# A change to a kernel

A Trainium2 kernel in raw Bass. Each change is traced through the code before it is run; then its result is given, and at the end why.

## The inputs

From the reference program:

~~~python
D_MODEL = 2048
BATCH = 1
SEQ = 256
DEPTH = 1
D_CONV = D_MODEL // 2
CONV_WIDTH = 3
N_HEADS = 16
N_KV_HEADS = 4
HEAD_DIM = 64
D_ATTN = N_HEADS * HEAD_DIM
D_KV = N_KV_HEADS * HEAD_DIM
WINDOW = 128
BLOCK = 128
ROPE_THETA = 10000.0
N_BRANCH = 2
D_FF = 5632
EPS = 1e-6
SPLIT_SIZES = (D_CONV, D_CONV, D_CONV, D_ATTN, D_KV, D_KV, D_MODEL, D_MODEL)
SPLIT_POINTS = tuple(int(p) for p in np.cumsum(SPLIT_SIZES)[:-1])
D_IN_PROJ = int(sum(SPLIT_SIZES))
D_MIX = D_MODEL
CONV_CH = D_MIX // 2
N_Q_HEADS = (D_MIX - CONV_CH) // HEAD_DIM
N_KV_HEADS_2 = 2
GQA_GROUP = N_Q_HEADS // N_KV_HEADS_2
ATTN_CH = N_Q_HEADS * HEAD_DIM
KV_CH = N_KV_HEADS_2 * HEAD_DIM
IN_COLS = 2 * CONV_CH + ATTN_CH + 2 * KV_CH
CONV_K = 31
ROT_DIM = HEAD_DIM // 4
ROPE_THETA_2 = 500000.0
N_KEYS = 128
N_EXPERTS = N_KEYS * N_KEYS
PEER_HEADS = 8
PEER_KEY_DIM = 256
PEER_HALF = PEER_KEY_DIM // 2
PEER_TOPK = 16
PEER_CHUNK = 128
_drawn_inputs = setup_inputs
def setup_inputs(seed=0):
    out = dict(first_inputs(seed))
    for name, value in second_inputs(seed + 1).items():
        if name != "x":
            out[name + "_2"] = value
    return out
def setup_inputs(seed=0):
    import zlib
    import numpy as np
    out = dict(_drawn_inputs(seed))
    spreads = {}
    factors = {'b_gate': 4.656,
     'sink_logits': 8.0,
     'norm1_g_2': 2.89,
     'conv_ln_g_2': 13.504,
     'conv_ln_b_2': 13.058,
     'q_norm_g_2': 7.602,
     'k_norm_g_2': 8.0,
     'attn_sinks_2': 164.902,
     'conv_dw_b_2': 6.001,
     'norm2_g_2': 5.788}
    for name, (base, spread) in spreads.items():
        noise = np.random.default_rng([zlib.crc32(name.encode()), seed]).standard_normal(out[name].shape)
        drawn = base * np.exp(spread * noise) if base else spread * noise
        out[name] = __import__('jax').numpy.asarray(drawn.astype(out[name].dtype))
    for name, factor in factors.items():
        out[name] = (out[name] * factor).astype(out[name].dtype)
    return out
~~~

## The kernel

This version passes the check below. Parts that the changes do not touch are left out, as marked.

~~~python
from contextlib import ExitStack
import numpy as np
import concourse.bass as bass
from concourse import mybir
F32 = mybir.dt.float32
F32R = mybir.dt.float32r
I32 = mybir.dt.int32
U32 = mybir.dt.uint32
ALU = mybir.AluOpType
ACT = mybir.ActivationFunctionType
AX = mybir.AxisListType
D = 2048
S = 256
EPS = 1e-6
NRAW = 5
NHI = 4
LOOK = 3
CONSTS = {}
PARAMS = {}
def _columns(table, sizes):
    at = 0
    for name, n in sizes:
        table[name] = (at, n)
# ... lines 24 to 30 stand in the diff
    c = np.zeros((128, N_CONST), np.float32)
    def put(name, a):
        at, n = CONSTS[name]
        c[:, at:at + n] = np.asarray(a, np.float32).reshape(128, n)
    put("ident", np.eye(128))
    put("mean", np.full((128, 128), 1.0 / 1024))
    q = np.arange(256).reshape(2, 128).T[:, :, None]
    k = np.arange(256)[None, None, :]
    put("mask1", np.where(np.abs(k - q) <= 128, 0.0, -1e30))
    put("mask2", np.where((k <= q) & (q - k < 128), 0.0, -1e30))
    inv = np.float32(10000.0) ** (-np.arange(32, dtype=np.float32) / np.float32(32))
    ang = (q.astype(np.float32) * inv[None, None, :]).astype(np.float32)
    put("cos", np.concatenate([np.cos(ang), np.cos(ang)], -1))
# ... lines 44 to 50 stand in the diff
        self.sem, self.n, self.queue, self.passed = sem, 0, [], {}
    def wait(self, *marks):
        for m in marks:
            if m is None:
                continue
            if isinstance(m, list):
                self.wait(*m)
                continue
            sem, value = m
            if self.passed.get(id(sem), 0) < value:
                self.passed[id(sem)] = value
                self.queue.append(lambda e, sem=sem, value=value: e.wait_ge(sem, value))
    def do(self, fn, *marks):
        self.wait(*marks)
        self.n += 1
        self.queue.append(lambda e: fn(e).then_inc(self.sem, 1))
        return (self.sem, self.n)
    def dma(self, fn, landing, *marks):
        self.wait(*marks)
        landing[1] += 16
        self.queue.append(lambda e: fn(e).then_inc(landing[0], 16))
        return (landing[0], landing[1])
    def run(self, e):
        for step in self.queue:
            step(e)
# ... lines 76 to 79 left out
def _program(nc, a, out, ctx):
    def sem(name):
        return ctx.enter_context(nc.semaphore(name))
    PE, DV, AC, PO, SP = [Engine(sem("s_" + n)) for n in ("pe", "dve", "act", "pool", "sp")]
    base = [16640]
    def at(name, shape, dt=F32, offset=None):
        size = 4 * int(np.prod(shape[1:]))
        if offset is None:
            offset = base[0]
            base[0] += (size + 31) // 32 * 32
            assert base[0] <= 229344, (name, base[0])
        return nc.alloc_sbuf_tensor_at(name, shape, dt, offset=offset)
    CONST = at("CONST", [128, N_CONST])
    PAR = at("PAR", [128, N_PARAM])
    SINK = at("SINK", [128, 2, 16])
    QKG = at("QKG", [128, 2, 64])
    SM = at("SM", [128, 256])
    ROT = at("ROT", [128, 12, 16])
# ... lines 98 to 105 stand in the diff
    XH = at("XH", [128, 16, S], F32R)
    XL = at("XL", [128, 16, S], F32R)
    FH = at("FH", [128, 16, S], F32R)
    FL = at("FL", [128, 16, S], F32R)
    arena = base[0]
    def over(name, shape, where, dt=F32):
        return at(name, shape, dt, offset=arena + where)
    K = 1024
    QT = over("QT", [128, 8, S], 0)
    KT = over("KT", [128, 4, S], 8 * K)
    V1 = over("V1", [128, 2, 256], 12 * K)
    GA = over("GA", [128, 16, S], 14 * K)
    GT = over("GT", [128, 4, S], 30 * K)
    AV = [over(f"AV{i}", [128, 4, S], 4 * K * i) for i in range(2)]
    GV = [over(f"GV{i}", [128, 4, S], 8 * K + 4 * K * i) for i in range(2)]
    GB1 = over("GB1", [128, D], 16 * K)
    QT2 = QT
    KT2 = over("KT2", [128, 2, S], 8 * K)
    V2 = over("V2", [128, 2, 128], 10 * K)
    PT2 = over("PT2", [128, 2, 16, 128], 11 * K)
    Z2 = over("Z2", [128, 2, 1280], 11 * K)
    KD2 = over("KD2", [128, 2, 2, 128], 21 * K)
    HP = over("HP", [128, 8, 286], 27 * K)
    SG = over("SG", [128, 4, S], 36 * K)
    SUB = over("SUB", [128, 2, 16, 128], 0)
    KEYT = over("KEYT", [128, 16, 128], 16 * K)
    QH = [over(f"QH{i}", [128, 4, S], 24 * K + 4 * K * i) for i in range(2)]
# ... lines 133 to 142 stand in the diff
    def const(name):
        o, n = CONSTS[name]
        return CONST[:, o:o + n]
    def par(name, i, n=1):
        o, _ = PARAMS[name]
        return PAR[:, o + i:o + i + n]
    ident = const("ident")
    def landing(name):
        return [sem(name), 0]
    l_x = landing("l_x")
    l_xt = [landing(f"l_x{t}") for t in range(2)]
# ... lines 154 to 160 stand in the diff
    m_x = [SP.dma(lambda e, t=t: e.dma_start(RES[:, t, :], xin[:, t, :]), l_xt[t]) for t in range(2)]
    m_const = SP.dma(lambda e: e.dma_start(CONST[:], a["consts"]), l_const)
    m_gb = SP.dma(lambda e: e.dma_start(GB[:], rows(a["norms"][0])), l_gb)
    m_par = PO.dma(lambda e: e.dma_start(PAR[:], a["params"]), l_par)
    for dst, src in ((SINK[:, 0, :], rows(a["sinks"][0])), (SINK[:, 1, :], rows(a["sinks"][1])),
                     (QKG[:, 0, :], rows(a["qkg"][0])), (QKG[:, 1, :], rows(a["qkg"][1])),
                     (POSI[:], a["pos"])):
        m_small = PO.dma(lambda e, dst=dst, src=src: e.dma_start(dst, src), l_small)
    units = []
    def add_units(name, groups, width=512):
        w = a[name]
        for g in groups:
            for u in range(w.shape[1]):
                units.append((w[g, u], 2 * width))
    add_units("w_in", [6, 7, 8, 2, 4, 0, 3, 5, 1, 9, 10, 11, 12])
    add_units("w_out_a", range(4))
    for g in range(4):
        add_units("w_in", [13 + g])
        add_units("w_o_attn", [g])
    add_units("w_mix_out", range(4))
    thirds = [range(0, 4), range(4, 8), range(8, 11)]
    for th in thirds:
        for q in th:
            add_units("ffn_w_up", [q, 11 + q])
        for g in range(4):
            for u in range(2 * th[0], 2 * th[-1] + 2):
                units.append((a["ffn_w_down"][g, u], 1024))
    add_units("w_in_2q", [0, 1])
    add_units("w_in_2kv", [0], 256)
    add_units("w_in_2c", [2, 0, 3, 1])
    for u0 in (4, 0):
# ... lines 192 to 198 stand in the diff
            while len(landed) <= min(i + NRAW - 1, len(units) - 1):
                j = len(landed)
                free = [hi_done[j - NRAW], lo_done[j - NRAW]] if j >= NRAW else None
                src, w = units[j]
                landed.append(SP.dma(lambda e, j=j, src=src, w=w: e.dma_start(RAW[:, j % NRAW, 0:w], src),
                                     l_raw[j % NRAW], free))
            w = units[i][1]
# ... lines 206 to 212 stand in the diff
    rate = [1]
    def advance(gens):
        while gens:
            try:
                next(gens[0])
                return
            except StopIteration:
                gens.pop(0)
    def step():
        advance(evacuations)
        for _ in range(rate[0]):
            advance(background)
    def settle():
        while evacuations:
            advance(evacuations)
    def flush():
        settle()
        while background:
            advance(background)
    groups = [0]
    acc_free = [None, None]
    def product(by_token, nk, xh, xl, ready, k0=0, width=512):
        pair = groups[0] % 2
        groups[0] += 1
        banks = [bank(2 * pair), bank(2 * pair + 1)]
        for u in range(nk // 2):
            if u == 3:
                settle()
            i = len(mm_done)
            prepare(i + LOOK)
            hi = HI[:, i % NHI, 0:2 * width].rearrange("p (k n) -> p k n", k=2)
            lo = LO[:, i % NHI, 0:2 * width].rearrange("p (k n) -> p k n", k=2)
            first, last = u == 0, u == nk // 2 - 1
            def fn(e, u=u, hi=hi, lo=lo, first=first, last=last):
                if by_token:
                    for t in range(2):
                        o = banks[t][:, 0:width]
                        for k in range(2):
                            x, y = (z[:, k0 + 2 * u + k, 128 * t:128 * t + 128] for z in (xh, xl))
                            f, l = first and k == 0, last and k == 1
                            e.matmul(o, x, hi[:, k, :], start=f, stop=False, skip_group_check=True)
                            e.matmul(o, x, lo[:, k, :], start=False, stop=False, skip_group_check=True)
                            m = e.matmul(o, y, hi[:, k, :], start=False, stop=l, skip_group_check=True)
                    return m
                for c in range(width // 128):
                    o = banks[c // 2][:, 256 * (c % 2):256 * (c % 2) + 256]
                    for k in range(2):
                        x, y = (z[:, k0 + 2 * u + k, :] for z in (xh, xl))
                        h, w = (z[:, k, 128 * c:128 * c + 128] for z in (hi, lo))
                        f, l = first and k == 0 and c % 2 == 0, last and k == 1 and c % 2 == 1
                        e.matmul(o, h, x, start=f, stop=False, skip_group_check=True)
                        e.matmul(o, h, y, start=False, stop=False, skip_group_check=True)
                        m = e.matmul(o, w, x, start=False, stop=l, skip_group_check=True)
                return m
            mm_done.append(PE.do(fn, hi_done[i], lo_done[i], acc_free[pair] if first else None,
                                 ready(k0 + 2 * u + 1)))
            step()
        return pair, banks, mm_done[-1]
    t_next = [0]
    t_free = [None] * 4
    def spare():
        i = t_next[0] % 4
        t_next[0] += 1
        return i, bank(4 + i), t_free[i]
    def rstd(ss, inv_n, v, y, m):
        m1 = DV.do(lambda e: e.tensor_scalar(v, ss, inv_n, EPS, ALU.mult, ALU.add), m)
        m2 = DV.do(lambda e: e.reciprocal(y, v), m1)
        m3 = AC.do(lambda e: e.activation(y, y, ACT.Sqrt), m2)
        m4 = DV.do(lambda e: e.tensor_tensor(ss, y, y, ALU.mult), m3)
        m5 = DV.do(lambda e: e.tensor_tensor(ss, ss, v, ALU.mult), m4)
        m6 = DV.do(lambda e: e.tensor_scalar(ss, ss, -0.5, 1.5, ALU.mult, ALU.add), m5)
        return DV.do(lambda e: e.tensor_tensor(y, y, ss, ALU.mult), m6)
# ... lines 285 to 300 left out
    def normed(parts, gb, m_g, free):
        y, m_y = scale_of(parts, m_ssq[0])
        m_un, marks, reads = {}, [], []
# ... lines 304 to 307 left out
        for q in range(4):
# ... lines 309 to 311 left out
            for t in range(2):
                i, b, fr = spare()
                def fn(e, q=q, t=t, b=b):
                    for j in range(4):
                        c = 128 * (4 * q + j)
                        m = e.transpose(b[:, 128 * j:128 * j + 128], UN[:, t, c:c + 128], ident)
                    return m
                m = PE.do(fn, m_un[q, t], fr, m_const)
                src = b.rearrange("p (k s) -> p k s", k=4)
# ... lines 321 to 328 left out
    def split(dh, dl, src, *m):
        mh = AC.do(lambda e: e.activation(dh, src, ACT.Copy), *m)
        ml = DV.do(lambda e: e.tensor_tensor(dl, src, dh.bitcast(F32), ALU.subtract), mh, *m)
        return [mh, ml]
    def two(b):
        return b.rearrange("p (c s) -> p c s", c=2)
    def attention(nkv, q_tok, k_tok, v_tok, qt_, kt_, sc, pt, mask, sink, at0, m_in, res_box):
        per = 8 // nkv
        m_q, m_k = [], []
        for t in range(2):
            for g in range(2):
                i, b, fr = spare()
                def fn(e, t=t, g=g, b=b):
                    for j in range(4):
                        c = 128 * (4 * g + j)
                        m = e.transpose(b[:, 128 * j:128 * j + 128], q_tok[:, t, c:c + 128], ident)
                    return m
# ... lines 346 to 351 left out
            i, b, fr = spare()
            def fn(e, t=t, b=b):
                for j in range(nkv):
                    m = e.transpose(b[:, 128 * j:128 * j + 128], k_tok[:, t, j, :], ident)
                return m
# ... lines 357 to 364 left out
        for qt in range(2):
            m_s = []
            for hh in range(4):
                for r in range(2):
                    i, b, fr = spare()
                    def fn(e, hh=hh, r=r, b=b, qt=qt):
                        for j in range(2):
                            h = 2 * hh + j
                            m = e.matmul(b[:, 256 * j:256 * j + 256],
                                         qt_[64 * r:64 * r + 64, h, 128 * qt:128 * qt + 128],
                                         kt_[64 * r:64 * r + 64, h // per, :], start=True, stop=True,
                                         skip_group_check=True)
                        return m
# ... lines 378 to 407 left out
            for g in range(4):
                for kb in range(2):
                    i, b, fr = spare()
                    def fn(e, g=g, kb=kb, b=b):
                        for j in range(4):
                            m = e.transpose(b[:, 128 * j:128 * j + 128], sc[:, 4 * g + j, 128 * kb:128 * kb + 128],
                                            ident)
                        return m
                    m = PE.do(fn, fr, m_n[g])
                    d = pt[:, kb, 4 * g:4 * g + 4, :]
                    src = b.rearrange("p (k s) -> p k s", k=4)
# ... lines 419 to 426 left out
            for half in range(2):
                i, b, fr = spare()
                def fn(e, half=half, b=b):
                    for h0 in range(4 * half, 4 * half + 4, per):
                        kv = h0 // per
                        c = 128 * (h0 - 4 * half)
                        for r in range(2):
                            for kb in range(2):
                                rhs = pt[:, kb, 2 * h0:2 * h0 + 2 * per, :].rearrange(
                                    "p (h r) s -> p r h s", r=2)[:, r]
                                m = e.matmul(b[64 * r:64 * r + 64, c:c + 128 * per],
                                             v_tok[:, kb, 64 * kv:64 * kv + 64], rhs,
                                             start=kb == 0, stop=kb == 1, skip_group_check=True)
                    return m
# ... lines 441 to 451 left out
    x_ready, m_un, m_un_read = normed(1, GB, m_gb, None)
# ... lines 453 to 459 left out
    def rope(dst, src, t, nh, m):
# ... lines 461 to 463 left out
        before = m_rope[-1] if m_rope else None
        m1 = DV.do(lambda e: e.tensor_tensor(dst, src, c, ALU.mult), m, m_un_read)
        m2 = DV.do(lambda e: e.tensor_tensor(w[:, :, 0:32], src[:, :, 32:64],
                                             s[:, :, 0:32].to_broadcast([128, nh, 32]), ALU.mult), before)
        m3 = DV.do(lambda e: e.tensor_tensor(w[:, :, 32:64], src[:, :, 0:32],
# ... lines 469 to 471 left out
    for g in range(2):
        pair, banks, m = product(True, 16, XH, XL, x_ready)
        free = []
        for t in range(2):
            r, _ = rope(q_tok[:, t, 512 * g:512 * g + 512].rearrange("p (h d) -> p h d", d=64),
                        banks[t].rearrange("p (h d) -> p h d", d=64), t, 8, m)
            free.append(r)
        acc_free[pair] = free
    pair, banks, m = product(True, 16, XH, XL, x_ready)
    free = []
    for t in range(2):
        r, w = rope(k_tok[:, t, :, 0:64], banks[t][:, 0:256].rearrange("p (h d) -> p h d", d=64), t, 4, m)
        m_rope.append(DV.do(lambda e, t=t: e.tensor_copy(k_tok[:, t, :, 64:128], k_tok[:, t, :, 0:64]), w))
        free += [r, AC.do(lambda e, t=t, b=banks[t]: e.activation(V1[:, t, :], b[:, 256:512], ACT.Copy), m, r)]
    acc_free[pair] = free
# ... lines 487 to 491 left out
    CT = GB[:, 0:1024].rearrange("p (c s) -> p c s", c=4)
    PR = GB[:, 1024:2048].rearrange("p (c s) -> p c s", c=4)
# ... lines 494 to 500 left out
    for half in range(2):
        pair, banks, m = product(False, 16, XH, XL, x_ready)
        acc_free[pair] = m_ct = [AC.do(lambda e, i=i, b=banks[i]: e.activation(CT[:, 2 * i:2 * i + 2, :], two(b),
                                                                              ACT.Copy), m, m_y) for i in range(2)]
        pair, banks, m = product(False, 16, XH, XL, x_ready)
        acc_free[pair] = m_pr = [DV.do(lambda e, i=i, b=banks[i]: e.tensor_tensor(
            PR[:, 2 * i:2 * i + 2, :], two(b), CT[:, 2 * i:2 * i + 2, :], ALU.mult), m, m_ct, m_y) for i in range(2)]
        m_cv = []
        for c in range(4):
            ct = 4 * half + c
            m1 = AC.do(lambda e, c=c, ct=ct: e.activation(CT[:, c, :], PR[:, c, :], ACT.Copy,
                                                          scale=par("cw1", 3 * ct + 1)), m_pr, m_par)
            m_cv.append(taps(CT[:, c, :], PR[:, c, :], "cw1", ct, m1))
        pair, banks, m = product(False, 16, XH, XL, x_ready)
        acc_free[pair] = m_b = [DV.do(lambda e, i=i, b=banks[i]: e.tensor_tensor(
            CT[:, 2 * i:2 * i + 2, :], two(b), CT[:, 2 * i:2 * i + 2, :], ALU.mult), m, m_cv) for i in range(2)]
# ... lines 517 to 526 left out
        pair, banks, m = product(False, 16, XH, XL, x_ready)
        acc_free[pair] = gate(GA[:, 4 * g:4 * g + 4, :], g, banks, m, 0)
# ... lines 529 to 531 left out
        pair, banks, m = product(False, 8, FH, FL, lambda k: y_conv[(k - 8) // 4], k0=8)
        acc_free[pair] = [DV.do(lambda e, i=i, b=banks[i], d=GA[:, 4 * g + 2 * i:4 * g + 2 * i + 2, :]:
                                e.tensor_tensor(d, two(b), d, ALU.mult), m, m_ga[g]) for i in range(2)]
# ... lines 535 to 538 left out
    for g in range(4):
        pair, banks, m = product(False, 16, XH, XL, x_ready)
        m_g = gate(GT[:], g, banks, m, 16, m_gt)
        acc_free[pair] = m_g
# ... lines 543 to 547 left out
        pair, banks, m = product(False, 8, FH, FL, lambda k: [box1[0], box1[1]])
# ... lines 549 to 551 left out
        acc_free[pair] = m_1
        d = GA[:, 4 * g:4 * g + 4, :]
        m_gt = DV.do(lambda e, d=d: e.tensor_tensor(d, d, GT[:], ALU.add), m_1, m_ya[g])
# ... lines 555 to 561 left out
    def residual(banks, m, g, last, *more):
        marks = []
        for t in range(2):
            d = RES[:, t, 512 * g:512 * g + 512]
            r = DV.do(lambda e, d=d, b=banks[t]: e.tensor_tensor(d, b, d, ALU.add), m, *more)
            marks.append(r)
            if last:
                squares(d, t, g, UN[:, t, 512 * g:512 * g + 512], r, un_free)
        return marks
    for g in range(4):
        pair, banks, m = product(True, 16, XH, XL, lambda k: mix_ready[k // 4])
        acc_free[pair] = residual(banks, m, g, True, m_x)
    m_x_read = mm_done[-1]
    x_ready, m_un, m_un_read = normed(4, GB, m_gb, m_x_read)
# ... lines 576 to 578 left out
    def centred(pair, dst, banks, c0, m, free, then):
        marks = []
        acc_free[pair] = marks
        for b in range(2):
            srcs = [(c, two(banks[b])[:, c % 2, :]) for c in (2 * b, 2 * b + 1)]
            for c, src in srcs:
                m1 = AC.do(lambda e, c=c, src=src: e.activation(dst[:, c, :], src, ACT.Identity,
# ... lines 586 to 591 left out
    m_down = m_y_read
    n_ff = 0
    for n, th in enumerate(thirds):
        act_ready = []
# ... lines 596 to 612 left out
        m_down = mm_done[-1]
# ... lines 614 to 620 left out
    x_ready, m_un, m_un_read = normed(4, GB1, m_gb1, m_x_read)
# ... lines 622 to 629 left out
        m = DV.do(lambda e, t=t: e.tensor_scalar(rot[0][:, t, :], const("invf"), SM[:, 14 + t:15 + t], None,
                                                 ALU.mult), m, m_const)
# ... lines 632 to 641 left out
    PI_ = 3.1415925
    m1 = DV.do(lambda e: e.tensor_scalar(rot[0], rot[0], PI_, -PI_, ALU.min, ALU.max), m)
    m2 = DV.do(lambda e: e.tensor_scalar(rot[2], rot[2], PI_, -PI_, ALU.min, ALU.max), m)
# ... lines 645 to 649 left out
    for g in range(3):
        w = 512 if g < 2 else 256
        pair, banks, m = product(True, 16, XH, XL, x_ready, width=w)
        free = []
# ... lines 654 to 659 left out
        acc_free[pair] = free
    m_bi_read = free
    m_qk = []
    for t in range(2):
# ... lines 664 to 678 left out
        ms = [DV.do(lambda e, o=o, r=r, f=f: e.tensor_tensor(o, r, f, ALU.mult), m, m_sin, m_cos)
              for o, r, f in ((w4[0], r1, c), (w4[1], r2, s), (w4[2], r2, c), (w4[3], r1, s))]
        m1 = DV.do(lambda e, r1=r1, w4=w4: e.tensor_tensor(r1, w4[0], w4[1], ALU.subtract), ms)
        m2 = DV.do(lambda e, r2=r2, w4=w4: e.tensor_tensor(r2, w4[2], w4[3], ALU.add), ms)
        kz = Z2[:, t, 1024:1152].rearrange("p (k d) -> p k d", k=2)
        m3 = [DV.do(lambda e, t=t, j=j, kz=kz: e.tensor_copy(KD2[:, t, :, 64 * j:64 * j + 64], kz), m1, m2)
              for j in range(2)]
        m4 = AC.do(lambda e, t=t: e.activation(V2[:, t, :], Z2[:, t, 1152:1280], ACT.Copy), z_done[t])
# ... lines 687 to 691 left out
    rate[0] = 2
    CV = GB[:].rearrange("p (c s) -> p c s", c=8)
# ... lines 694 to 706 left out
    def causal_pool(c, m_h):
# ... lines 708 to 710 left out
        for k in range(1, 31):
            mk = PO.do(lambda e, k=k: e.tensor_scalar(w[k % 2], HP[:, c, k:k + S], par("cw2", 31 * c + k), 0.0,
                                                      ALU.mult, ALU.add), pool_sum[k % 2])
            m_cv[c] = pool_sum[k % 2] = PO.do(lambda e, k=k: e.tensor_tensor(CV[:, c, :], CV[:, c, :], w[k % 2],
                                                                            ALU.add), mk, m_cv[c])
    pool_sum = [None, None]
    m_h = None
    for half in range(2):
        pair, banks, m = product(False, 16, XH, XL, x_ready)
        acc_free[pair] = m_sg = [AC.do(lambda e, c=c, half=half, banks=banks: e.activation(
            SG[:, c, :], two(banks[c // 2])[:, c % 2, :], ACT.Sigmoid, bias=par("b2", 8 + 4 * half + c)), m, m_h,
            arena_free) for c in range(4)]
        pair, banks, m = product(False, 16, XH, XL, x_ready)
        m_h = [DV.do(lambda e, c=c, half=half, banks=banks: e.scalar_tensor_tensor(
            out=HP[:, 4 * half + c, 30:286], in0=two(banks[c // 2])[:, c % 2, :], scalar=par("b2", 4 * half + c),
            in1=SG[:, c, :], op0=ALU.add, op1=ALU.mult), m, m_sg) for c in range(4)]
        acc_free[pair] = m_h
        if half == 0:
            causal_pool(0, m_h)
            causal_pool(1, m_h)
            background.append(causal([2, 3], m_h))
        else:
            causal_pool(4, m_h)
            background.append(causal([5, 6, 7], m_h))
    m_x_read = mm_done[-1]
    while 1 not in box2:
        step()
    box1["pt_read"] = box2["sc_free"]
    un_free.append(box2["sc_free"])
    rate[0] = 1
    for g in range(4):
        pair, banks, m = product(True, 8, FH, FL, lambda k: [box2[0], box2[1]], k0=8)
        acc_free[pair] = residual(banks, m, g, False, m_res)
    flush()
    i, b, fr = spare()
    mu = b[:, 0:S]
    HV = HP[:].rearrange("p c s -> p (c s)")[:, 0:2048].rearrange("p (c s) -> p c s", c=8)
    def summed(o, src):
        def fn(e):
            for c in range(8):
                m = e.matmul(o, const("mean"), src[:, c, :], start=c == 0, stop=c == 7)
            return m
        return fn
    m = PE.do(summed(mu, CV), fr, m_cv)
    m = DV.do(lambda e: e.tensor_tensor(CV, CV, mu.unsqueeze(1).to_broadcast([128, 8, S]), ALU.subtract), m)
    t_free[i] = m_c = m
    m = AC.do(lambda e: e.activation(HV, CV, ACT.Square), m)
    i, b, fr = spare()
    var = b[:, 0:S]
    m = PE.do(summed(var, HV), fr, m)
    vv, yy = SG[:, 0, :], SG[:, 1, :]
    m = DV.do(lambda e: e.tensor_copy(SG[:, 2, :], var), m)
    t_free[i] = m
    m = rstd(SG[:, 2, :], 1.0, vv, yy, m)
    m = DV.do(lambda e: e.tensor_tensor(CV, CV, yy.unsqueeze(1).to_broadcast([128, 8, S]), ALU.mult), m)
    conv_ready = []
    for half in range(2):
        ms = [AC.do(lambda e, c=c: e.activation(HV[:, c, :], CV[:, c, :], ACT.Silu, bias=par("lnb", c),
                                                scale=par("lng", c)), m) for c in range(4 * half, 4 * half + 4)]
        conv_ready.append(split(FH[:, 4 * half:4 * half + 4, :], FL[:, 4 * half:4 * half + 4, :],
                                HV[:, 4 * half:4 * half + 4, :], ms, m_down))
    m_gb = SP.dma(lambda e: e.dma_start(GB[:], rows(a["norms"][4])), l_gb, ms)
    m_keys = SP.dma(lambda e: e.dma_start(KEYT[:], a["keys"]), l_keys, box2["pt_read"], ms)
    for g in range(4):
        pair, banks, m = product(True, 8, FH, FL, lambda k: conv_ready[k // 4])
        acc_free[pair] = residual(banks, m, g, True, m_res)
    x_ready, m_un, m_un_read = normed(4, GB, m_gb, m_x_read)
    NEG = -3.0e38
    chosen = [None, None]
    def best(v, idx, s, m):
        m = DV.do(lambda e: e.max(v[:, 0:8], s), m)
        ma = DV.do(lambda e: e.max_index(idx[:, 0:8], v[:, 0:8], s), m)
        m = DV.do(lambda e: e.match_replace(s, v[:, 0:8], s, NEG), m, ma)
        m = DV.do(lambda e: e.max(v[:, 8:16], s), m)
        return DV.do(lambda e: e.max_index(idx[:, 8:16], v[:, 8:16], s), m, ma)
    last_choice = [None]
# ... lines 787 to 797 stand in the diff
        for i in range(4):
            m_i.append(best(v16[:, 16 * i:16 * i + 16], i16[:, 16 * i:16 * i + 16], SUB[:, t, 4 * g + i, :],
                            [m_sub[t][g], before, m_un]))
            yield
        m = DV.do(lambda e: e.tensor_copy(f16, i16), m_i)
        sh = [128, 16, 16]
        ms = []
        for h in range(2):
            cand = CAND[:, h]
            m_c = DV.do(lambda e, h=h, cand=cand: e.tensor_tensor(
                cand, v16[:, 32 * h:32 * h + 16].unsqueeze(2).to_broadcast(sh),
                v16[:, 32 * h + 16:32 * h + 32].unsqueeze(1).to_broadcast(sh), ALU.add), m_i)
            ms.append(best(vals[:, 16 * h:16 * h + 16], cidx[:, 16 * h:16 * h + 16],
                           cand.rearrange("p i k -> p (i k)"), m_c))
            yield
        v2 = vals.rearrange("p (h k) -> p h k", k=16)
        m1 = DV.do(lambda e: e.tensor_tensor(dd, v2, v2[:, :, 0:1].to_broadcast([128, 2, 16]), ALU.subtract), ms)
        m_e = AC.do(lambda e: e.activation(dd, dd, ACT.Exp), m1)
        for p, (op, n) in enumerate(((ALU.logical_shift_right, 4), (ALU.bitwise_and, 15))):
# ... lines 817 to 833 stand in the diff
        last_choice[0] = [m_x2, m_gate]
        if g == 3:
# ... lines 836 to 842 stand in the diff
        acc_free[pair] = m_qh = [AC.do(lambda e, i=i, qh=qh, b=banks[i]: e.activation(
            qh[:, 2 * i:2 * i + 2, :], two(b), ACT.Copy), m, qh_free[g % 2], box2["pt_read"], conv_ready)
            for i in range(2)]
        for t in range(2):
            i, b, fr = spare()
            def fn(e, g=g, t=t, b=b, qh=qh):
                for j in range(4):
                    m = e.matmul(b[:, 128 * j:128 * j + 128], qh[:, j, 128 * t:128 * t + 128], KEYT[:, 4 * g + j, :],
                                 start=True, stop=True, skip_group_check=True)
                return m
            m = PE.do(fn, fr, m_qh, m_keys)
            qh_free[g % 2] = m
            d = SUB[:, t, 4 * g:4 * g + 4, :]
            t_free[i] = DV.do(lambda e, b=b, d=d: e.tensor_copy(d, b.rearrange("p (k s) -> p k s", k=4)), m,
# ... lines 857 to 915 stand in the diff
    def _(e):
        SP.run(e)
    @block.gpsimd
    def _(e):
        PO.run(e)
    @block.scalar
    def _(e):
        AC.run(e)
    @block.vector
    def _(e):
        DV.run(e)
    @block.tensor
    def _(e):
        PE.run(e)
def _units(w, width=512):
    k, n = w.shape
    return np.ascontiguousarray(w.reshape(k // 256, 2, 128, n // width, width).transpose(3, 0, 2, 1, 4)).reshape(
        n // width, k // 256, 128, 2 * width)
def _columns_of(v):
    v = v.reshape(v.shape[:-1] + (v.shape[-1] // 128, 128))
    return np.moveaxis(np.moveaxis(v, -1, 0), -1, 1).reshape(128, -1)
def kernel(**inputs):
    import concourse.bacc as _bacc
    from concourse.bass_utils import run_bass_kernel_spmd as _run
    g = {k: np.asarray(v) for k, v in inputs.items()}
    w2 = g["w_in_2"]
    d = {
        "x": g["x"].reshape(S, D),
        "consts": constants(),
        "params": np.concatenate([
            _columns_of(g["conv_a_w"][0]), _columns_of(g["ffn_conv_w"][0]), _columns_of(g["ffn_conv_b"][0]),
            _columns_of(g["b_gate"][0]), _columns_of(g["b_in_2"][:2048]), _columns_of(g["conv_dw_w_2"]),
            _columns_of(g["conv_dw_b_2"]), _columns_of(g["conv_ln_g_2"]), _columns_of(g["conv_ln_b_2"])], axis=1),
        "norms": np.stack([g["norm_mix_g"][0], g["norm_ffn_g"][0], g["norm_final_g"], g["norm1_g_2"],
                           g["norm2_g_2"]]),
        "sinks": np.stack([g["sink_logits"][0], g["attn_sinks_2"]]),
        "qkg": np.stack([g["q_norm_g_2"], g["k_norm_g_2"]]),
        "pos": g["positions_2"].reshape(2, 128).T,
        "b_qkv_2": g["b_in_2"][2048:],
        "w_in": _units(g["w_in"][0]),
        "w_out_a": _units(g["w_out_a"][0]),
        "w_o_attn": _units(g["w_o_attn"][0]),
        "w_mix_out": _units(g["w_mix_out"][0]),
        "ffn_w_up": _units(g["ffn_w_up"][0]),
        "ffn_w_down": _units(g["ffn_w_down"][0]),
        "w_in_2q": _units(w2[:, 2048:3072]),
        "w_in_2kv": _units(w2[:, 3072:], 256),
        "w_in_2c": _units(w2[:, :2048]),
# ... lines 964 to 971 stand in the diff
    for name, v in d.items():
        v = np.ascontiguousarray(v)
        arrays[f"in_{name}"] = v
        a[name] = nc.dram_tensor(f"in_{name}", v.shape, mybir.dt.from_np(v.dtype), kind="ExternalInput").ap()
    out = nc.dram_tensor("out_0", (S, D), F32, kind="ExternalOutput").ap()
    program(nc, a, out)
    r = _run(nc, [arrays], core_ids=[0])
    return r.results[0]["out_0"].reshape(1, S, D)
~~~

## The check

Each version is built for the chip and then run in the instruction-level simulator with its race detector on. The run must end, and the outputs must be finite and agree with the reference within bounds. A version can fail by a data race, a semaphore race, a deadlock, NaN or inf, wrong values, a read of memory that it has not written, or a refusal by the build. The simulator fills memory that was never written with NaN and refuses most reads of bytes that still belong to an earlier tile.

## Change 1, to the kernel above

~~~diff
--- before.py
+++ after.py
@@ -24,7 +24,7 @@
         at += n
     return at
 N_CONST = _columns(CONSTS, [("ident", 128), ("mean", 128), ("mask1", 512), ("mask2", 512), ("cos", 128),
-                            ("sin", 128), ("invf", 8), ("iota", 16)])
+                            ("sin", 128), ("invf", 8), ("iota", 128)])
 N_PARAM = _columns(PARAMS, [("cw1", 24), ("fw", 264), ("fb", 88), ("bg", 32), ("b2", 16), ("cw2", 248), ("cb2", 8),
                             ("lng", 8), ("lnb", 8)])
 def constants():
@@ -44,7 +44,7 @@
     put("sin", np.concatenate([-np.sin(ang), np.sin(ang)], -1))
     invf = np.float32(500000.0) ** (-np.arange(0, 16, 2, dtype=np.float32) / np.float32(16))
     put("invf", np.tile(invf, (128, 1)))
-    put("iota", np.tile(np.arange(16), (128, 1)))
+    put("iota", np.tile(np.arange(128), (128, 1)))
     return c
 class Engine:
     def __init__(self, sem):
@@ -98,8 +98,8 @@
     POSI = at("POSI", [128, 2], I32)
     RES = at("RES", [128, 2, D])
     UN = at("UN", [128, 2, D])
+    gb_at = base[0]
     GB = at("GB", [128, D])
-    ring0 = base[0]
     RAW = at("RAW", [128, NRAW, 1024])
     HI = at("HI", [128, NHI, 1024], F32R)
     LO = at("LO", [128, NHI, 1024], F32R)
@@ -133,10 +133,12 @@
     CAND = GB[:].rearrange("p (h i k) -> p h i k", i=16, k=16)
     CANE = over("CANE", [128, 2, 16, 16], 32 * K)
     assert arena + 40 * K <= 229344, arena
-    NG = (arena - ring0) // (8 * K)
-    G = at("G", [128, NG, D], offset=ring0)
-    TK = at("TK", [128, 3, 384], offset=arena + 32 * K + 2 * K)
-    HID = at("HID", [128, 2, 128], offset=arena + 16 * K)
+    TK = over("TK", [128, 3, 384], 34 * K)
+    GM = [UN[:].rearrange("p t (k s) -> p (t k) s", s=S), over("GM1", [128, 16, S], 0)[:],
+          over("GM2", [128, 16, S], 16 * K)[:]]
+    HB = over("HB", [128, 4, S], 32 * K)
+    GOH = over("GOH", [128, 2, 2, 8, 32], 36 * K, F32R)
+    OH2 = at("OH2", [128, 2, 8, 128], F32R, offset=gb_at)
     PS = ctx.enter_context(nc.psum_tensor("PS", [128, 4096], F32))
     def bank(i):
         return PS[:, 512 * i:512 * i + 512]
@@ -154,7 +156,6 @@
     l_const, l_par, l_small, l_gb, l_gb1, l_keys, l_out = [landing("l_" + n) for n in
                                                       ("const", "par", "small", "gb", "gb1", "keys", "out")]
     l_raw = [landing(f"l_raw{i}") for i in range(NRAW)]
-    l_g = [landing(f"l_g{i}") for i in range(NG)]
     def rows(v, n=128):
         return v.partition_broadcast(n)
     xin = a["x"].rearrange("(t p) d -> p t d", p=128)
@@ -192,7 +193,12 @@
         for g in range(4):
             units.extend((a["w_out_2"][g, u0 + u], 1024) for u in range(4))
     add_units("peer_w_q", range(4))
+    for c in range(8):
+        add_units("peer_ut", range(4 * c, 4 * c + 4))
+        for g in range(4):
+            units.extend((a["peer_v"][g, 8 * c + u], 1024) for u in range(8))
     landed, hi_done, lo_done, mm_done = [], [], [], []
+    lows = [DV]
     def prepare(n):
         while len(hi_done) <= min(n, len(units) - 1):
             i = len(hi_done)
@@ -206,7 +212,7 @@
             raw, hi, lo = RAW[:, i % NRAW, 0:w], HI[:, i % NHI, 0:w], LO[:, i % NHI, 0:w]
             used = mm_done[i - NHI] if i >= NHI else None
             hi_done.append(AC.do(lambda e, raw=raw, hi=hi: e.activation(hi, raw, ACT.Copy), landed[i], used))
-            lo_done.append(DV.do(lambda e, raw=raw, hi=hi, lo=lo: e.tensor_tensor(
+            lo_done.append(lows[0].do(lambda e, raw=raw, hi=hi, lo=lo: e.tensor_tensor(
                 lo, raw, hi.bitcast(F32), ALU.subtract), hi_done[i], landed[i], used))
     background = []
     evacuations = []
@@ -787,11 +793,11 @@
     def choose(t, g):
         T = TK[:, t, :]
         dd = T[:, 32 * g:32 * g + 32].rearrange("p (h k) -> p h k", k=16)
-        ex = T[:, 128 + 32 * g:160 + 32 * g].bitcast(I32)
+        halves = [T[:, 128 * p + 32 * g:128 * p + 32 * g + 32] for p in (1, 2)]
         W = TK[:, 2, :]
         v16, i16, f16 = W[:, 0:64], W[:, 64:128].bitcast(U32), W[:, 128:192]
         vals, cidx, sel = W[:, 192:224], W[:, 224:256].bitcast(U32), W[:, 256:288].bitcast(U32)
-        self_, both, sm = W[:, 288:320], W[:, 320:352], W[:, 352:354]
+        self_, sm = W[:, 288:320], W[:, 352:354]
         f4 = f16.rearrange("p (h s k) -> p h s k", s=2, k=16)
         before = last_choice[0]
         m_i = []
@@ -817,17 +823,14 @@
             m1 = DV.do(lambda e, op=op, n=n: e.tensor_scalar(sel, cidx, n, None, op), ms, m1)
             m1 = DV.do(lambda e: e.tensor_copy(self_, sel), m1)
             w = self_.unsqueeze(2).to_broadcast([128, 32, 16])
-            io = const("iota").unsqueeze(1).to_broadcast([128, 32, 16])
+            io = const("iota")[:, 0:16].unsqueeze(1).to_broadcast([128, 32, 16])
             c3 = CANE[:].rearrange("p h k m -> p (h k) m")
             m1 = DV.do(lambda e, w=w, io=io, c3=c3: e.tensor_tensor(c3, io, w, ALU.is_equal), m1)
             m1 = DV.do(lambda e, p=p: e.tensor_tensor(CANE[:], CANE[:], f4[:, :, p, :].unsqueeze(2).to_broadcast(
                 [128, 2, 16, 16]), ALU.mult), m1, m)
-            dst = both if p == 0 else self_
-            m1 = DV.do(lambda e, dst=dst, c3=c3: e.tensor_reduce(dst, c3, AX.X, ALU.add), m1)
+            m1 = DV.do(lambda e, p=p, c3=c3: e.tensor_reduce(halves[p], c3, AX.X, ALU.add), m1)
             yield
-        m1 = DV.do(lambda e: e.scalar_tensor_tensor(out=both, in0=both, scalar=128.0, in1=self_, op0=ALU.mult,
-                                                    op1=ALU.add), m1)
-        m_x2 = DV.do(lambda e: e.tensor_copy(ex, both), m1)
+        m_x2 = m1
         m1 = DV.do(lambda e: e.tensor_reduce(sm, dd, AX.X, ALU.add), m_e)
         m1 = DV.do(lambda e: e.reciprocal(sm, sm), m1)
         m_gate = DV.do(lambda e: e.tensor_tensor(dd, dd, sm.unsqueeze(2).to_broadcast([128, 2, 16]), ALU.mult), m1)
@@ -836,7 +839,8 @@
             chosen[t] = [m_x2, m_gate]
     m_sub = [[], []]
     qh_free = [None, None]
-    rate[0] = 1
+    rate[0] = 3
+    lows[0] = PO
     for g in range(4):
         pair, banks, m = product(False, 16, XH, XL, x_ready)
         qh = QH[g % 2]
@@ -857,59 +861,130 @@
                               conv_ready, box2["pt_read"], box2[1])
             m_sub[t].append(t_free[i])
         if g < 3:
-            background.append(choose(0, g))
+            background.extend(choose(t, g) for t in range(2))
     m_keys_read = m
-    m_mm_end = mm_done[-1]
+    background.extend(choose(t, 3) for t in range(2))
+    o, _ = CONSTS["mask1"]
+    TAB = CONST[:, o:o + 1024].rearrange("p (i s) -> p i s", i=4)
+    m_tab = []
+    def tables():
+        turned = []
+        for t in range(2):
+            i, b, fr = spare()
+            def fn(e, t=t, b=b):
+                for j in range(3):
+                    m = e.transpose(b[:, 128 * j:128 * j + 128], TK[:, t, 128 * j:128 * j + 128], ident)
+                return m
+            turned.append((i, b, PE.do(fn, fr, chosen)))
+        read = [m for _, _, m in turned]
+        for t, (i, b, _) in enumerate(turned):
+            c = slice(128 * t, 128 * t + 128)
+            tmp = GOH[:, t, 0, 0:4, :].rearrange("p a b -> p (a b)")
+            m1 = DV.do(lambda e, b=b, c=c: e.tensor_copy(TAB[:, 0:2, c], b[:, 128:384].rearrange(
+                "p (i s) -> p i s", i=2)), read)
+            m2 = DV.do(lambda e, b=b, tmp=tmp: e.tensor_copy(tmp, b[:, 0:128]), read)
+            m3 = DV.do(lambda e, tmp=tmp, c=c: e.tensor_copy(TAB[:, 2, c], tmp.bitcast(F32)), m2)
+            m4 = DV.do(lambda e, b=b, tmp=tmp, c=c: e.tensor_tensor(TAB[:, 3, c], b[:, 0:128], tmp.bitcast(F32),
+                                                                    ALU.subtract), m2)
+            t_free[i] = [m1, m2, m4]
+            m_tab.extend([m1, m3, m4])
+        return read
+    gm_read = [[m_un_read], [], []]
+    gm_ready = [None] * 8
+    oh_read = [None, None]
+    EQ = PAR[:, 0:512].rearrange("p (i t k) -> p i t k", i=2, t=8)
+    def gates(r, spread):
+        marks = []
+        built = [None, None]
+        def build(blk):
+            k, ts = blk % 2, slice(8 * blk, 8 * blk + 8)
+            m_oh = DV.do(lambda e: e.tensor_tensor(
+                OH2[:, k], const("iota").unsqueeze(1).to_broadcast([128, 8, 128]),
+                TAB[:, 1, ts].unsqueeze(2).to_broadcast([128, 8, 128]), ALU.is_equal), m_tab, oh_read[k])
+            m = DV.do(lambda e: e.tensor_tensor(
+                EQ[:, k], const("iota")[:, 32 * r:32 * r + 32].unsqueeze(1).to_broadcast([128, 8, 32]),
+                TAB[:, 0, ts].unsqueeze(2).to_broadcast([128, 8, 32]), ALU.is_equal), m_tab, oh_read[k])
+            built[k] = [m_oh] + [DV.do(lambda e, j=j: e.tensor_tensor(
+                GOH[:, k, j], EQ[:, k], TAB[:, 2 + j, ts].unsqueeze(2).to_broadcast([128, 8, 32]), ALU.mult), m,
+                oh_read[k]) for j in range(2)]
+        build(0)
+        yield
+        for blk in range(32):
+            k = blk % 2
+            if blk < 31:
+                build(blk + 1)
+            for _ in range(spread if blk % 4 else max(spread - 1, 1)):
+                yield
+            if k == 0:
+                i, b, fr = spare()
+            def fn(e, k=k, b=b):
+                for j in range(8):
+                    o = b[:, 256 * k + 32 * j:256 * k + 32 * j + 32]
+                    e.matmul(o, OH2[:, k, j, :], GOH[:, k, 0, j, :], start=True, stop=False, skip_group_check=True)
+                    m = e.matmul(o, OH2[:, k, j, :], GOH[:, k, 1, j, :], start=False, stop=True,
+                                 skip_group_check=True)
+                return m
+            m_pe = oh_read[k] = PE.do(fn, built[k], fr if k == 0 else None)
+            if k:
+                src = b.rearrange("p (t k) -> p k t", k=32)
+                for c in range(2):
+                    slot = (2 * r + c) % 3
+                    t_free[i] = AC.do(lambda e, c=c, slot=slot, src=src, blk=blk: e.activation(
+                        GM[slot][:, :, 8 * blk - 8:8 * blk + 8], src[:, 16 * c:16 * c + 16, :], ACT.Copy), m_pe,
+                        gm_read[slot])
+                marks = t_free[i]
+        gm_ready[2 * r] = gm_ready[2 * r + 1] = marks
+    m_down = mm_done[-1]
+    hb_free = None
+    staged = [None] * 4
+    def weighted(c, j, m, src, down):
+        assert gm_ready[c] is not None
+        gm = GM[c % 3][:, 4 * j:4 * j + 4, :]
+        m = DV.do(lambda e, gm=gm, src=src: e.tensor_tensor(src, src, gm, ALU.mult), m, gm_ready[c])
+        gm_read[c % 3].append(m)
+        return split(FH[:, 4 * j:4 * j + 4, :], FL[:, 4 * j:4 * j + 4, :], src, m, down)
+    def hidden(pair, banks, m, c, j, down, act_ready):
+        nonlocal hb_free
+        acc_free[pair] = m1 = [AC.do(lambda e, i=i: e.activation(HB[:, 2 * i:2 * i + 2, :], two(banks[i]), ACT.Gelu),
+                                     m, hb_free) for i in range(2)]
+        yield
+        hb_free = weighted(c, j, m1, HB[:], down)
+        act_ready.append(hb_free)
+    for c in range(8):
+        act_ready = []
+        if c == 0:
+            for j in range(4):
+                pair, banks, m = product(False, 16, XH, XL, x_ready)
+                acc_free[pair] = staged[j] = [AC.do(lambda e, i=i, j=j, b=banks[i]: e.activation(
+                    GM[2][:, 4 * j + 2 * i:4 * j + 2 * i + 2, :], two(b), ACT.Gelu), m, m_keys_read) for i in range(2)]
+                if j == 0:
+                    while background:
+                        advance(background)
+                    gm_read[1] = list(chosen)
+                    hb_free = tables()
+                    background.append(gates(0, 1))
+                    rate[0] = 2
+            flush()
+            lows[0] = DV
+            rate[0] = 1
+            for j in range(4):
+                act_ready.append(weighted(0, j, staged[j], GM[2][:, 4 * j:4 * j + 4, :], m_down))
+                gm_read[2].extend(act_ready[-1])
+        else:
+            for j in range(4):
+                pair, banks, m = product(False, 16, XH, XL, x_ready)
+                evacuations.append(hidden(pair, banks, m, c, j, m_down, act_ready))
+        if c % 2 == 0 and c < 6:
+            background.append(gates(c // 2 + 1, 3))
+        for g in range(4):
+            pair, banks, m = product(True, 16, FH, FL, lambda k: act_ready[k // 4])
+            acc_free[pair] = m_r = residual(banks, m, g, False, m_un)
+            if c == 7:
+                m_st = SP.dma(lambda e, g=g: e.dma_start(
+                    out.rearrange("(t p) d -> p t d", p=128)[:, :, 512 * g:512 * g + 512],
+                    RES[:, :, 512 * g:512 * g + 512]), l_out, m_r)
+        m_down = mm_done[-1]
     assert len(mm_done) == len(units)
-    flush()
-    background.append(choose(0, 3))
-    flush()
-    background.extend(choose(1, g) for g in range(4))
-    XP, YP = PS[:, 0:2048], PS[:, 2048:4096]
-    row_done = []
-    n_row = [0]
-    def gather(table, t, s):
-        i = n_row[0]
-        n_row[0] += 1
-        idx = TK[:, t, 128 + s:129 + s].bitcast(I32)
-        free = row_done[i - NG] if i >= NG else [m_mm_end, m_keys_read, chosen[0]]
-        return i % NG, PO.dma(lambda e: e.indirect_dma_start(
-            out=G[:, i % NG, :], out_offset=None, in_=a[table],
-            in_offset=bass.IndirectOffsetOnAxis(ap=idx, axis=0)), l_g[i % NG], free, chosen[t])
-    order = [(tab, t, s) for t in range(2) for tab in ("u", "v") for s in range(128)]
-    queued = []
-    m_xp = m_out = None
-    hid = HID
-    m_last = None
-    for n, (tab, t, s) in enumerate(order):
-        while len(queued) <= min(n + NG - 1, len(order) - 1):
-            tb, tt, ss_ = order[len(queued)]
-            if chosen[tt] is None:
-                flush()
-            queued.append(gather({"u": "peer_u", "v": "peer_v"}[tb], tt, ss_))
-        slot, m_g = queued[n]
-        row = G[:, slot, :]
-        if tab == "u":
-            if s == 0:
-                m_xp = DV.do(lambda e, t=t: e.tensor_copy(XP, UN[:, t, :]), m_un, m_mm_end, m_sub, m_last)
-            row_done.append(DV.do(lambda e, t=t, s=s, row=row: e.tensor_tensor_reduce(
-                row, row, XP, 1.0, 0.0, ALU.mult, ALU.add, hid[:, t, s:s + 1]), m_g, m_xp))
-            if s == 127:
-                m = AC.do(lambda e, t=t: e.activation(hid[:, t, :], hid[:, t, :], ACT.Gelu), row_done[-1])
-                m_a = DV.do(lambda e, t=t: e.tensor_tensor(hid[:, t, :], hid[:, t, :], TK[:, t, 0:128], ALU.mult), m,
-                            chosen[t])
-        elif s == 0:
-            m_last = DV.do(lambda e, t=t, row=row: e.tensor_scalar(YP, row, hid[:, t, 0:1], None, ALU.mult), m_g,
-                           m_a, m_out, [f for f in t_free])
-            row_done.append(m_last)
-        else:
-            m_last = DV.do(lambda e, t=t, s=s, row=row: e.scalar_tensor_tensor(
-                out=YP, in0=row, scalar=hid[:, t, s:s + 1], in1=YP, op0=ALU.mult, op1=ALU.add), m_g, m_last)
-            row_done.append(m_last)
-            if s == 127:
-                m_out = DV.do(lambda e, t=t: e.tensor_tensor(UN[:, t, :], YP, RES[:, t, :], ALU.add), m_last, m_xp)
-                m_st = SP.dma(lambda e, t=t: e.dma_start(out[128 * t:128 * t + 128, :], UN[:, t, :]), l_out, m_out)
-        step()
     SP.wait(m_st)
     block = ctx.enter_context(nc.Block())
     @block.sync
@@ -964,8 +1039,8 @@
         "w_out_2": _units(g["w_out_2"]),
         "peer_w_q": _units(g["peer_w_q_2"]),
         "keys": g["peer_sub_keys_2"].transpose(3, 0, 1, 2).reshape(128, 16, 128),
-        "peer_u": g["peer_u_2"],
-        "peer_v": g["peer_v_2"],
+        "peer_ut": _units(g["peer_u_2"].T),
+        "peer_v": _units(g["peer_v_2"]),
     }
     nc = _bacc.Bacc("TRN2", target_bir_lowering=False, num_devices=1)
     arrays, a = {}, {}
~~~

### Trace

1. The diff in order.
- `iota` widens from 16 to 128 columns.
- `ring0`, `NG`, `G`, `HID` and the `l_g` semaphores go. `GM`, `HB`, `GOH` and `OH2` alias `UN`, the arena and `GB`.
- `units` gains eight chunks of `peer_ut` and `peer_v`. `lows` chooses DV or PO for the low parts.
- `choose` writes two index halves to `TK[:, t, 128:384]`.
- The background rate becomes 3, and both token tiles are chosen in the background.
- The indirect gather loop is replaced by `tables`, `gates`, `weighted`, `hidden` and eight up/down chunks. Banks 0-3 hold products and banks 4-7 are spares.
- The output is stored from `RES` in four column blocks. The host packs `u.T` and `v` as units.

2. Space, in bytes. N_CONST is 1672, so CONST is 6688. From 16640: CONST 23328, PAR (696 columns) 26112, SINK 26240, QKG 26752, SM 27776, ROT 28544, POSI 28576, RES 44960, UN 61344, GB 69536, RAW 90016, and six 16384-byte buffers end at 188320. The arena end is 188320 + 40960 = 229280, against 229344. It fits by 64 bytes. OH2 is 2·8·128·4 = 8192 bytes at 61344, exactly GB.

3. Do the arena aliases clobber live data? GM1 covers 0-16K (SUB), GM2 16-32K (KEYT, QH), HB 32-36K (CANE, TK below 36K), and GOH 36-40K (tail of TK row 1, and row 2).
- GM1 is first written by AC after `gm_read[1] = list(chosen)`, and SUB's readers are in `best`, before `chosen`.
- GM2 is first written by the staged Gelu, which waits for `m_keys_read`, the last key matmul; that matmul reads both KEYT and QH.
- HB waits for `hb_free = tables()`, the TK transposes, which wait for `chosen`.
- `tmp` in GOH is written after `read`, which holds both transposes, so the t=0 write at 36K cannot overtake the t=1 read of TK row 1. W at 37K is last used by `m_gate`, a part of `chosen`.
All close.

4. OH2 over GB: CAND is used by DV before `chosen`, and the first OH2 write waits for `m_tab`. TAB covers mask1 and mask2, adjacent 512-column tables whose attention is long finished. EQ covers PAR columns 0-511, including part of `cw2`. The PO readers of `cw2` end in `m_cv`, which PE awaits for the mean and DV awaits through it. `lng` and `lnb` start at 680, outside EQ. GM0 over UN waits for `m_un_read`; the definition of that mark is left out, and its name and the `reads` list fit the UN transposes.

5. `choose`: p=0 reduces `cidx >> 4` against the first key set into columns 128+32g, and p=1 the low four bits into 256+32g. With g=3 the last column is 383, inside 384. `m_x2 = m1` is the last reduce. `sel` is rewritten after the previous `m1`, and CANE is rewritten after the same chain. `both` has no reader left. The generators run one at a time, because `advance` serves only `gens[0]`; `before` guards W.

6. `tables`: after transposing, partitions are choices and the free axis is tokens. Row 0 of TAB is the first key, row 1 the second, and rows 2 and 3 are the rounded gate and its remainder. `m4` has one PSUM input and one SBUF input, which is legal by the Trainium skill on PSUM. `t_free[i] = [m1, m2, m4]` covers all bank readers.

7. `gates(r)`: for token j, OH2 is one-hot over the second key and GOH is the gate where the first key equals 32r+k. The matmul gives expert (32r+k)·128+p at row p, matching the old `both*128 + self`. Repeated experts add up, as they should. Block 0 builds slot 0, block 1 builds slot 1 before block 0's matmul, and block 2 rewrites slot 0 only after `oh_read[0]`, PE of block 0. Block 31 fills tokens 248-255. Each odd block copies 16 tokens to two slots, so all 256 columns are written. `oh_read` survives between generators. EQ's rewrite is guarded by the same PE mark, which waited for GOH's two readers of EQ.

8. Do start flags hurt? Sixteen start/stop pairs share a bank, at columns 256k+32j. Each pair is adjacent, so no `start` falls between a start and its accumulation. The Trainium skill on PSUM says that such a start clears bits, not data, so finished sums stay. A bank is held across yields from even to odd block; could another `spare()` take it? After `tables`, only `gates` calls `spare`, and one generator runs at a time. AC reads only after the odd block's PE mark. Closed.

9. Three-slot rotation. `gates(0)` writes slots 0, 1; `gates(1)` 2, 0; `gates(2)` 1, 2; `gates(3)` 0, 1. These equal c % 3. `gates(1)` is recorded after chunk 0's `weighted`, with `gm_read[0]` and `gm_read[2]` holding those reads. The risk is `gates(2)` into slot 2 while chunk 2's j=3 evacuation still has to read it. Its first copy comes at about the seventh advance (1+2+3 yields first). The j=3 hidden needs two advances, and `step` serves evacuations first, so the read is in `gm_read[2]` by then. `gates(3)` into slot 1 against chunk 4 has the same margin.

10. Are gates finished in time for the assert? A spread of 3 gives 1 + 24·3 + 8·2 = 89 yields, finishing on the 90th advance. From chunk 0's downs to chunk 2's first `weighted` there are 32+64+8 = 104 steps before it. The same distance holds for r=2 and r=3. `gates(0)` is drained by `flush()` before its use. The assert holds.

11. `hidden`: the body sets `acc_free[pair]` at the next product's first step, and the pair is needed one product later. HB is rewritten after `hb_free`, both split marks. `act_ready[3]` is first needed at u=6, after `settle()` at u=3. FH/FL are overwritten after the previous chunk's `m_down`. Loop variables are generator arguments or default values.

12. Units: `peer_ut` has 32 groups of 8 units, and 4c to 4c+3 are chunk c. `peer_v` has 4 groups of 64, and 8c+u matches rows 2048c onward. Order is four ups, then four downs, as the products run. k-tile 4j+cc matches `gm`.

13. PO low parts: `tensor_tensor` on three SBUF operands touches no PSUM. The PO mark replaces the DV mark in `lo_done`, and both PE and the RAW reload wait for it. The F32R output on this engine is the one less certain legality; the Trainium skill does not say. Every mark waited for is recorded earlier, so FIFO queues cannot form a cycle.

14. Output: `residual` waits for `m_un` before altering RES, and adds eight chunks in DV order. Each of four stores waits for both token marks of its columns; the final wait is for the full 64 increments of `l_out`, which needs all four.

15. Weighing: no fault was found. The riskiest new access is the overwriting of a GM slot by `gates` during an unfinished chunk, closed by `gm_read[slot]` together with evacuations being advanced first. The remaining doubts are F32R on PO and marks in omitted lines. The forecast is a pass.

Verdict before the run: it passes the check (chance of passing: 83 in 100).

### Result

The version passed the check.

## Why change 1 passed

A near version failed with a data race:

~~~text
RaceCondition: Single-core race (core 0)
WRITE(GOH_92) without proper synchronization with prior op READ(TK_88) which is PE instruction #12273, but this WRITE is only synchronized with PE instructions through #12271.
Prior Instruction I-28795 :  PE Matmult out=[dt.float32@PS_set+3712:[[4096, 128], [1, 128]]] in=[dt.float32@CONST_49_set:[[1672, 128], [1, 128]], dt.float32@TK_88_set+512:[[1152, 128], [1, 128]]] start_tensor_calc=True stop_tensor_calc=True is_transpose=True tile_size=(128, 128) tile_position=(0, 0) 
[cut]
~~~

From that version to this one (the hunks that bear on the fault; 7 others are left out):

~~~diff
--- before.py
+++ after.py
@@ -870,4 +869,5 @@
     m_tab = []
     def tables():
+        turned = []
         for t in range(2):
             i, b, fr = spare()
@@ -876,10 +876,12 @@
                     m = e.transpose(b[:, 128 * j:128 * j + 128], TK[:, t, 128 * j:128 * j + 128], ident)
                 return m
-            m = PE.do(fn, fr, chosen)
+            turned.append((i, b, PE.do(fn, fr, chosen)))
+        read = [m for _, _, m in turned]
+        for t, (i, b, _) in enumerate(turned):
             c = slice(128 * t, 128 * t + 128)
             tmp = GOH[:, t, 0, 0:4, :].rearrange("p a b -> p (a b)")
             m1 = DV.do(lambda e, b=b, c=c: e.tensor_copy(TAB[:, 0:2, c], b[:, 128:384].rearrange(
-                "p (i s) -> p i s", i=2)), m)
-            m2 = DV.do(lambda e, b=b, tmp=tmp: e.tensor_copy(tmp, b[:, 0:128]), m, arena_read[0])
+                "p (i s) -> p i s", i=2)), read)
+            m2 = DV.do(lambda e, b=b, tmp=tmp: e.tensor_copy(tmp, b[:, 0:128]), read)
             m3 = DV.do(lambda e, tmp=tmp, c=c: e.tensor_copy(TAB[:, 2, c], tmp.bitcast(F32)), m2)
             m4 = DV.do(lambda e, b=b, tmp=tmp, c=c: e.tensor_tensor(TAB[:, 3, c], b[:, 0:128], tmp.bitcast(F32),
~~~

The tightest place is `tmp` in `tables`. Counted from the arena, `TK` row 1 spans bytes 36352 to 37888 and `GOH` starts at 36864, so the t=0 `tmp` (512 bytes) covers columns 128 to 256 of `TK[:, 1]`. The t=1 transpose with j=1 reads exactly those columns. The write must therefore follow both transposes. `read = [m for _, _, m in turned]`, passed to `m2`, secures that, because every `PE.do` is recorded before any `DV.do`.

The near version recorded t=0's copies first. There `m2` waited only for its own `m` and `arena_read[0]`. The contents of `arena_read[0]` are not printed, but the t=1 transposes were not yet recorded, so neither could hold their mark.

The message fits. The prior read `TK_88_set+512` is 384 + 128, row 1 at column 128. `PS_set+3712` is bank 7 at column 128, hence j=1. The write was synchronised through PE #12271, likely t=0's last transpose, while the read is #12273. The writer is not printed in the cut message; it is likely `m2` of t=0.

The rule comes from the message: a write that overlaps an earlier PE read must wait for that read. The shared bytes come from the code's offsets.

The trace in hindsight. The forecast was right. Step 3 decided it: it saw that the t=0 `tmp` write lies over `TK` row 1 and closed it with `read`, the very order missing in the near version. Step 15 ranked the `GM` slots as riskier.

Step 10 is one step short: chunk 2's first `weighted` runs on the second advance of `hidden`, so the first step of the next product also comes before it, which makes 105 steps and not 104. The margin over 90 advances only grows. Recounted and confirmed: the arena end of 229280, the 89 yields, the first `gates(2)` copy on the seventh advance, and the 64 increments of `l_out`.

Step 4 rested on left-out lines for `m_un_read`. Step 13 left F32R written by PO open; the run settles that the build and simulator accept it, and on a chip it is not run.

To carry over. When scratch tiles alias a table that several PE transposes still read, compute the byte ranges across all rows, and check that the first scratch write waits for every transpose whose source it covers, including those of later loop trips.
